# A change to a kernel

A Trainium2 kernel in raw Bass. Each change is traced through the code before it is run; then its result is given, and at the end why.

## The inputs

From the reference program:

~~~python
D_MODEL = 1024
BATCH = 1
SEQ = 256
DEPTH = 2
CHUNK = 64
N_A_LAYERS = DEPTH // 2
N_B_LAYERS = DEPTH - N_A_LAYERS
MIX_WIDTH = D_MODEL
MEM_TOKENS = 256
MEM_HEADS = 4
MEM_WIDTH = D_MODEL // 4
MEM_HEAD_DIM = MEM_WIDTH // MEM_HEADS
A_WIDTH = MIX_WIDTH - MEM_WIDTH
A_HEADS = 4
A_HEAD_DIM = A_WIDTH // A_HEADS
A_CONV = 4
B_HEAD_DIM = 64
B_HEADS = A_WIDTH // B_HEAD_DIM
B_WIDTH = B_HEADS * B_HEAD_DIM
BAND_CHUNKS = 9
BAND = BAND_CHUNKS * CHUNK
KV_PAD = BAND - CHUNK
MAX_REL = 128
REL_SIZE = MAX_REL + CHUNK
D_FF = ((8 * D_MODEL // 3 + 127) // 128) * 128
FFN_CONV = 3
A_IN = 4 * A_WIDTH + 2 * A_HEADS + MEM_WIDTH
B_IN = B_WIDTH + MEM_WIDTH
EPS = 1e-6
GRID_W = 64
CTX_LEN = 256
NA_HEADS = 8
NA_HEAD_DIM = 64
NA_WIDTH = NA_HEADS * NA_HEAD_DIM
NA_KH = 8
NA_KW = 16
HG_HEADS = 4
HG_KEY_DIM = 128
HG_VAL_DIM = 128
HG_KEY = HG_HEADS * HG_KEY_DIM
HG_VAL = HG_HEADS * HG_VAL_DIM
HG_CHUNK = 32
D_FF_2 = 2816
CONV_W = 3
N_EVEN = (DEPTH + 1) // 2
N_ODD = DEPTH // 2
def setup_inputs(seed=0):
    out = dict(first_inputs(seed))
    for name, value in second_inputs(seed + 1).items():
        if name != "x":
            out[name + "_2"] = value
    return out
def setup_inputs(seed=0):
    import zlib
    import numpy as np
    out = dict(_drawn_inputs(seed))
    spreads = {}
    factors = {'a_conv_b': 6.293,
     'ffn_conv_b': 3.687,
     'norm_mix_w_2': 4.556,
     'norm_ffn_w_2': 5.873,
     'na_rpb_2': 8.0,
     'hg_lb_logits_2': 8.0,
     'hg_norm_w_2': 8.0,
     'od_conv_b_2': 64.0,
     'ffn_conv_b_2': 8.0,
     'final_norm_w_2': 8.228}
    for name, (base, spread) in spreads.items():
        noise = np.random.default_rng([zlib.crc32(name.encode()), seed]).standard_normal(out[name].shape)
        drawn = base * np.exp(spread * noise) if base else spread * noise
        out[name] = __import__('jax').numpy.asarray(drawn.astype(out[name].dtype))
    for name, factor in factors.items():
        out[name] = (out[name] * factor).astype(out[name].dtype)
    return out
~~~

## The kernel

This version passes the check below. Parts that the changes do not touch are left out, as marked.

~~~python
import concourse.bass as bass
from concourse import mybir
from contextlib import ExitStack
FP = mybir.dt.float32
FR = mybir.dt.float32r
U32 = mybir.dt.uint32
ACT = mybir.ActivationFunctionType
ALU = mybir.AluOpType
AXX = mybir.AxisListType.X
P = 128
D = 1024
KB = D // P
T = 256
EPS = 1e-6
FF = 2816
NI = FF // 256
# ... lines 17 to 22 left out
HGH = 4
CH = 32
NCH = T // CH
B_BESIDE = """kv_v0 kv_v0 b_q0 b_q0 - kv_k1 kv_k1 - kv_v1 kv_v1 - b_q1 b_q1 - kv_k2 kv_k2 - kv_v2 kv_v2 -
              b_q2 b_q2 - - b_out0 - b_out1 - b_out0 - b_out1 - b_out0 b_out1 b_out0 b_out1""".split()
OUT_PARTS = ((6, 7, 0), (1, 2), (3,), (4,))
A_BESIDE = "a_v0 a_v0 a_v1 a_v1 a_v2 a_v2 a_qk0 a_qk0 a_qk1 a_qk1".split()
# ... lines 30 to 62 left out
        self.unit, self.kind, self.half, self.src = unit, kind, half, src
        self.number, self.banked, self.filled = number, banked, filled
def plan():
    jobs, unit, number, banked, last, ada, seen, split = {}, 0, 0, 0, [], {}, 0, [0]
    for name, units, kind, src in STREAM:
# ... lines 68 to 71 left out
        for u in range(units):
            for half in range(2 if kind.endswith("2") else 1):
                fills = kind not in ("ada", "col", "ffn")
                out.append(Job(unit + u, kind, half, src, number, banked if fills else None, banked))
                number += kind not in ("ada", "col")
                banked += fills
            last.append(number)
            split.append(split[-1] + (kind not in ("ada", "col")))
        jobs[name] = out
        unit += units
    return jobs, unit, last, ada, split
JOBS, NU, LAST, ADA, SPLIT = plan()
JOBS["e_nv0"], JOBS["e_nv1"] = JOBS["e_nv"][:3], JOBS["e_nv"][3:]
# ... lines 85 to 93 left out
def weight_slot(v):
    return SPLIT[v] % SLOTS
def ahead(v):
# ... lines 97 to 102 stand in the diff
    u0, extra = JOBS[name][2].unit - 2, JOBS[name][8].unit - JOBS[name][2].unit - 6
    def unit(i, r):
        return u0 + 3 * i + r + (max(0, min(i, NI - 1) - 2 + (r > 1 and i < NI - 1)) if extra else 0)
    return unit, 3 + extra
def pieces_beside(order):
    out = {}
    for n, name in enumerate(order):
        if name in ("b_out0", "b_out1"):
            j, again = JOBS[name][0], order[:n].count(name)
            out[n] = ("part", (j, OUT_PARTS[again], not again, JOBS["b_out1"][0].unit + 1))
        elif name != "-":
            out[n] = (order[:n].count(name), JOBS[name][0])
    return out
BESIDE_N = {n: (n, JOBS["e_nv1"][0]) for n in range(2)}
BESIDE_N.update({slot: ("part", (JOBS["e_out"][n], blocks, blocks[0] == 4, JOBS["e_out"][1].unit)) for slot, n, blocks in
                 ((4, 0, (4, 5)), (8, 0, (6,)), (12, 0, (7,)), (16, 1, (4, 5)), (18, 1, (6,)))})
E_BEGUN = {n: (4, 5, 6, 7) for n in range(2)}
BESIDE_A, BESIDE_B = pieces_beside(A_BESIDE), pieces_beside(B_BESIDE)
VECS = {}
_at = 0
for _n, _w in [("mix_g", 16), ("ffn_g", 16), ("kv_g", 8), ("fin_g", 8), ("mix_w2", 16), ("ffn_w2", 16),
               ("fin_w2", 8), ("a_conv", 60), ("a_head", 6), ("ffn_conv", 4 * NI * 8), ("od_conv", 32),
               ("ada_b", 96), ("hg_lb", 16), ("hg_w", 4), ("cc", 16), ("gate_b", 8)]:
    VECS[_n] = (_at, _w)
    _at += _w
NVEC = _at
# ... lines 129 to 135 left out
def build(nc, io, out):
    JN = JOBS
    with ExitStack() as ctx:
        def sb(name, shape, dt=FP):
            return ctx.enter_context(nc.sbuf_tensor(name, shape, dt))
        def sem(name):
            return ctx.enter_context(nc.semaphore(name))
# ... lines 143 to 157 left out
        vec = sb("vec", [P, NVEC])
# ... lines 159 to 162 left out
        rs = sb("rs", [P, T])
# ... lines 164 to 168 left out
        h_rs = sb("h_rs", [P, HGH, 2])
# ... lines 170 to 173 left out
        def area(at, *shape):
            n = 1
            for s in shape:
                n *= s
            assert at + n <= arena_floats, (at, n)
            a = arena[:, at:at + n]
            if len(shape) == 1:
                return a
            if len(shape) == 2:
                return a.rearrange("p (a b) -> p a b", b=shape[1])
            return a.rearrange("p (a b c) -> p a b c", b=shape[1], c=shape[2])
# ... lines 185 to 209 left out
        m_y = [m_sq, area(11392, 2, T)]
        a_p = [area(8704 + 256 * i, 256) for i in range(4)]
        a_t = area(9728, 2, 256)
# ... lines 213 to 219 stand in the diff
        def v_halves(n):
            at = v_one[:, :, n * P:n * P + P]
            return bass.AP(tensor=at.tensor, offset=at.offset, ap=[list(at.ap[0]), [MH * P, 2], [P + 64, 2], [1, 64]])
# ... lines 223 to 227 left out
        xt = area(4096, 2, D)
        gate_wide = area(6144, D)
        final_rows = area(7168, D)
        y_part = [area(8704, 512), area(10240, 512)]
        xt_sq = [area(arena_floats - KB * T + 512 * n, 512) for n in range(4)]
        t_rows = t[:].rearrange("p k n -> p (k n)").rearrange("p (a b) -> p a b", b=D)
# ... lines 234 to 261 left out
        od_low = [area(8704, 2, T), area(9216, 2, T)]
# ... lines 263 to 273 left out
        def psum(name):
            return ctx.enter_context(nc.psum_tensor(name, [P, 512], FP))
# ... lines 276 to 291 left out
        def tile(h, qb, q, k, w, v, mix, bufs, bias=None, needs=None):
            pr = (h % 2) * 64
            return dict(w=w, pr=pr, qb=qb, mix=mix + h // 2, bias=bias, v=v, p=bufs[0], needs=needs,
                        t=bufs[1], q=q[pr:pr + 64, h // 2, qb * P:qb * P + P], k=k(slice(pr, pr + 64), h // 2, w))
# ... lines 296 to 300 left out
        def memory_tiles(layer, q, bufs, needs):
            return [tile(h, qb, q, lambda p, c, w: mkv[p, layer, 0, c * T:c * T + w], T,
                         [mkv[:, layer, 1, kb * 256 + h * 64:kb * 256 + h * 64 + 64] for kb in range(2)],
                         6, bufs, needs=needs) for h, qb in paired(4)]
        T_A = memory_tiles(0, qm, (a_p, a_t), "a_qm")
# ... lines 306 to 308 left out
                  band[:, h, P * qb:P * qb + P * (qb + 1)].unsqueeze(1), f"b_q{h // 4}")
             for h, qb in paired(BH)]
        T_N = [tile(h, qb, nq, lambda p, c, w: nk[c][p, 0:w], 512,
# ... lines 312 to 319 stand in the diff
        NARROW = ([Dn[0], Dn[1]], [Dn[2][:, 0:T], Dn[2][:, T:512]], [N0[:, 0:T], Dn[3][:, 0:T]])
        WIDE = ([Dn[0], Dn[1], M0], [Dn[2][:], Dn[3][:]], [N0[:, 0:T]])
        ld = {n: sem(f"ld_{n}") for n in ("x", "vec", "con", "gate", "ctx", "band", "nbias", "hcons", "finw", "crow")}
# ... lines 323 to 325 left out
        raw_used = [sem(f"raw_used{i}") for i in range(RING)]
        unit_hi = sem("unit_hi")
        job_done, job_evac = sem("job_done"), sem("job_evac")
# ... lines 329 to 341 stand in the diff
        SIX = (1, 3, 5, 7)
        GP_SIX = (1, 5, 7)
        def pieces(h):
            b = 3 * (h // 2)
            return (b, b + 1, 0) if h % 2 == 0 else (b + 2, b + 1, 64)
        def evacuated(name):
            j = JOBS[name][0]
            return j.banked
        def stored(name):
            return JOBS[name][-1].banked + 1
# ... lines 352 to 357 left out
        def _(sp):
            for i in range(4):
                c, b2 = slice(512 * i, 512 * i + 512), slice(2 * i, 2 * i + 2)
                if i > 1:
                    sp.dma_start(t[:, b2, :], io["mem"][:, b2, :]).then_inc(ld_mem[i], 16)
                sp.dma_start(raw[0][:, c], io["units"][0][:, c]).then_inc(ld_first[i] if i < 3 else raw_full[0], 16)
            sp.dma_start(x[:], io["x"]).then_inc(ld["x"], 16)
            sp.dma_start(raw[1][:], io["units"][1]).then_inc(raw_full[1], 16)
            sp.dma_start(vec[:], io["vecs"]).then_inc(ld["vec"], 16)
            sp.dma_start(raw[2][:], io["units"][2]).then_inc(raw_full[2], 16)
            sp.dma_start(gw[:], io["gate"]).then_inc(ld["gate"], 16)
            sp.dma_start(con[:], io["cons"]).then_inc(ld["con"], 16)
            sp.dma_start(raw[3][:], io["units"][3]).then_inc(raw_full[3], 16)
            whole = NU // RING
            with sp.Fori(1, whole) as g:
                for r in range(RING):
                    sp.wait_ge(raw_used[r], g)
                    sp.dma_start(raw[r][:], io["units"][bass.ds(RING * g + r, 1)].rearrange("a p n -> (a p) n")) \
                        .then_inc(raw_full[r], 16)
            for v in range(whole * RING, NU):
# ... lines 378 to 385 stand in the diff
        def _(gp):
            def add_squares(stat_number):
                two, done = sq[:, 0:2, :], GP_SIX.index(stat_number)
                for i in (1, 2):
                    gp.wait_ge(R["sq_done"], 4 * stat_number + i + 1)
                    if i == 2:
                        gp.wait_ge(R["sq_pair"], 2 * done + 1)
                    nc.gpsimd.tensor_tensor(two, two, sq[:, 2 * i:2 * i + 2, :], ALU.add).then_inc(R["sq_pair"], 1)
                gp.wait_ge(R["sq_pair"], 2 * done + 2)
                nc.gpsimd.tensor_tensor(sq[:, 0, :], sq[:, 0, :], sq[:, 1, :], ALU.add).then_inc(R["sq_six"], 1)
            nc.gpsimd.memset(ones[:], 1.0).then_inc(R["ones_set"], 1)
            nc.gpsimd.memset(sc[:], 0.0).then_inc(R["sc_clear"], 1)
            nc.gpsimd.memset(hd_hi[:].bitcast(FP), 0.0).then_inc(R["pick_clear"], 1)
            nc.gpsimd.memset(hd_lo[:].bitcast(FP), 0.0).then_inc(R["pick_clear"], 1)
            gp.wait_ge(ld["con"], 16)
            gp.dma_start(c_row, io["crow"]).then_inc(ld["crow"], 16)
            for h in range(MH):
                gp.wait_ge(R["ml_e"], h + 1)
# ... lines 404 to 406 left out
            gp.wait_ge(R["ml_s"], MH)
            gp.dma_start(t[:], io["ctx"]).then_inc(ld["ctx"], 16)
            gp.wait_ge(R["ml_rs"], 1)
            for h in range(2):
                full, half, pr = pieces(h)
                hp = slice(pr, pr + 64)
                if h:
                    gp.wait_ge(R["ml_h"], 2)
                nc.gpsimd.tensor_tensor(m_hm[:, full, :], ao[:, full, :], m_v[:, h, :], ALU.mult).then_inc(R["ml_h"], 1)
                gp.wait_ge(R["ml_h"], 2 * h + 1)
                nc.gpsimd.tensor_tensor(m_hm[hp, half, :], ao[hp, half, :], m_v[hp, h, :], ALU.mult).then_inc(R["ml_h"], 1)
            add_squares(1)
            gp.wait_ge(R["rs_done"], 3)
            gp.dma_start(band, io["band"]).then_inc(ld["band"], 16)
            gp.wait_ge(R["at_o"], len(T_A) + 8)
            gp.dma_start(ctxx, io["ctx"]).then_inc(ld["ctx"], 16)
            gp.wait_ge(R["at_o"], len(T_A) + len(T_B))
            fin_g = vc("fin_g", 0, KB).unsqueeze(2).to_broadcast([P, KB, P])
            nc.gpsimd.tensor_tensor(gain_sq, fin_g, fin_g, ALU.mult).then_inc(R["gain_sq"], 1)
            gp.wait_ge(R["gain_sq"], 1)
            nc.gpsimd.tensor_scalar(gain_sq, gain_sq, EPS, 1.0 / D, ALU.add, ALU.mult).then_inc(R["gain_sq"], 1)
            gp.wait_ge(R["h_lo_done"], KB * 7)
            gp.dma_start(t[:].rearrange("p k n -> p (k n)")[:, 0:1536], io["hcons"]).then_inc(ld["hcons"], 16)
            gp.wait_ge(R["mix_lo_done"], MIX["hg"])
            gp.dma_start(nbias, io["nax"]).then_inc(ld["nbias"], 16)
            add_squares(5)
# ... lines 433 to 438 stand in the diff
            made, stats, applied, copied = [0], [0], [0], [0]
            def hi(v):
                act.wait_ge(raw_full[v % RING], 16 * (v // RING + 1))
# ... lines 442 to 444 left out
            def rows_out():
                name, j = MODS[copied[0]]
                if copied[0] % 4 == 3:
                    act.wait_ge(*used(j.unit))
                    if copied[0] > 3:
                        act.wait_ge(R["ada_turned"], copied[0] // 4)
                    A.activation(ada_row[:], m_rows, ACT.Copy).then_inc(R["ada_out"], 1)
# ... lines 452 to 457 left out
            def jobs(name, after=None):
                for n, j in enumerate(JOBS[name]):
                    upto(ahead(j.unit))
                    if after:
                        if LAST[j.unit] == j.number + 1:
                            upto(ahead(j.unit) + 1)
                        act.wait_ge(job_evac, j.banked + 1)
                        after(n, j)
            def square(src, i):
                A.activation(sq[:, 2 * i:2 * i + 2, :], src[:, 2 * i:2 * i + 2, :], ACT.Square) \
                    .then_inc(R["sq_done"], 1)
            def root(dst=rs[:]):
                stats[0] += 1
                act.wait_ge(R["rv_done"], stats[0])
                A.activation(dst, var[:], ACT.Sqrt).then_inc(R["rs_done"], 1)
# ... lines 473 to 495 left out
            def attention(tl, t0, g0, banks, beside={}, after={}, extra={}):
                pairs = len(tl) // 2
                SB_, PT_, OB = banks
                for s in range(pairs + 3):
                    if s < pairs:
                        for i in (2 * s, 2 * s + 1):
# ... lines 502 to 505 left out
                            A.activation(a["p"][g % 4][:, 0:a["w"]], SB_[g % len(SB_)][:, 0:a["w"]], ACT.Exp,
                                         bias=small[g % 4][:, 0:1], scale=1.0 if a["bias"] is None else -1.0,
# ... lines 508 to 644 left out
            for i in range(4):
                b2, c = slice(2 * i, 2 * i + 2), slice(512 * i, 512 * i + 512)
                act.wait_ge(ld_mem[i], 16)
                A.activation(h_hi[:, b2, T:512], t[:, b2, :], ACT.Copy).then_inc(R["ctx_hi"], 1)
# ... lines 649 to 652 left out
                A.activation(whi[0][:, c], raw[0][:, c], ACT.Copy).then_inc(R["piece_hi"] if i < 3 else unit_hi, 1)
            made[0] = 1
            act.wait_ge(ld["x"], 16)
# ... lines 656 to 658 left out
            for i in range(4):
                c = slice(512 * i, 512 * i + 512)
                A.activation(whi[1][:, c], raw[1][:, c], ACT.Copy).then_inc(R["piece_hi"] if i < 3 else unit_hi, 1)
            made[0] = 2
            act.wait_ge(R["ones_set"], 1)
            A.activation(h_rs[:, 0, 0:1], ones[:, 0:1], ACT.Sqrt)
            upto(2)
            root()
            act.wait_ge(ld["vec"], 16)
            for i in range(4):
# ... lines 669 to 681 stand in the diff
                    .then_inc(R["cc_ready"], 1)
# ... lines 683 to 688 stand in the diff
                A.activation(g_row[0:4, 2, :], g_row[0:4, 2, :], ACT.Exp).then_inc(R["gate_e"], 1)
# ... lines 690 to 697 stand in the diff
                    act.wait_ge(R["row_ready"], 1)
                    A.activation(g_row[0:4, 5, :], g_row[0:4, 5, :], ACT.Exp, scale=-1.0).then_inc(R["em_exp"], 1)
            jobs("a_qk", a_keys)
            def output_gate(n):
                j = JOBS["a_o"][n]
                act.wait_ge(job_evac, j.banked + 1)
# ... lines 704 to 732 left out
            for heads in (slice(0, 3), slice(3, 4)):
                act.wait_ge(R["ml_rv"], heads.stop)
                A.activation(m_v[:, heads, :], m_v[:, heads, :], ACT.Sqrt, scale=float(MD)).then_inc(R["ml_rs"], 1)
# ... lines 736 to 740 left out
            act.wait_ge(ld["ctx"], 16)
# ... lines 742 to 767 left out
            def ctx_hi(k, b):
# ... lines 769 to 887 left out
            def od_rests(j):
                n = WIDE_BANK[j.number]
                for c, b in enumerate(wide_banks(j)):
                    if c == 0:
                        act.wait_ge(R["od_half"], n + 1)
                    else:
                        act.wait_ge(job_done, j.number + 1)
                    if c == 0 and n > 1:
                        act.wait_ge(job_evac, j.banked - 1)
                    A.activation(od_low[n % 2][:, c, :], b[:, 0:T], ACT.Copy).then_inc(R["od_low"], 1)
# ... lines 898 to 920 left out
            def row_square(n):
                act.wait_ge(R["x_ready"], 4 * 3 + n + 1)
                A.activation(xt_sq[n], xt[:, n // 2, 512 * (n % 2):512 * (n % 2) + 512], ACT.Square, scale=1.0 / 32.0,
                             accum_out=h_ss[:, n // 2, n % 2:n % 2 + 1]).then_inc(R["fin_sq"], 1)
            def row_root(tb):
                act.wait_ge(R["fin_rv"], tb + 1)
                A.activation(h_rs[:, tb, 0:1], h_rs[:, tb, 0:1], ACT.Sqrt).then_inc(R["fin_rs"], 1)
            A.activation(h_rs[:, 3, 0:1], ones[:, 0:1], ACT.Sqrt)
            row_square(0)
# ... lines 930 to 935 stand in the diff
        def _(dve):
            V = nc.vector
            steps, made, stats, applied, rounded = [0], [0], [0], [0], [0]
            def step(ins):
                ins.then_inc(dve_step, 1)
                steps[0] = steps[0] + 1
            def sync():
                dve.wait_ge(dve_step, steps[0])
# ... lines 944 to 953 left out
            def bank(j):
                return L[j.banked % 2]
            def jobs(name, evac, after={}, rest_behind=()):
                for n, j in enumerate(JOBS[name]):
                    upto(ahead(j.unit) - (n in rest_behind))
                    dve.wait_ge(job_done, j.number + 1)
                    evac(n, j, bank(j)).then_inc(job_evac, 1)
                    upto(ahead(j.unit))
                    if n in after:
                        after[n]()
            def both(dst, j):
                n = WIDE_BANK[j.number]
                for c, b in enumerate(wide_banks(j)):
                    dve.wait_ge(R["od_low"], 2 * n + c + 1)
# ... lines 968 to 971 left out
            def pair(ap):
                return ap.rearrange("p (a b) -> p a b", b=T)
            def stat(dim=D):
                dve.wait_ge(R["ss_done"], stats[0] + 1)
# ... lines 976 to 978 left out
                V.reciprocal(var[:], var[:]).then_inc(R["rv_done"], 1)
# ... lines 980 to 987 left out
            def apply(g, src=None, dst=None, shift=None, col=0, before=None, to_h=True):
                src = x if src is None else src
# ... lines 990 to 1015 left out
            def over_rows(ap):
                return ap.unsqueeze(1).to_broadcast([P, 2, T])
            def conv(y, src, taps, bias, offsets):
                for n, (w, o) in enumerate(zip(taps, offsets)):
                    for c in range(2):
                        if n == 0:
                            ins = V.tensor_scalar(y[:, c, :], src[:, c, :], w(c), bias(c), ALU.mult, ALU.add)
                        else:
                            a, b = (0, T - o) if o > 0 else (-o, T)
                            d = y[:, c, o:T] if o > 0 else y[:, c, 0:T + o]
                            ins = V.scalar_tensor_tensor(d, src[:, c, a:b], w(c), d, ALU.mult, ALU.add)
                        if n == len(taps) - 1 and c == 1:
                            return ins
                        step(ins)
                    sync()
            def attention(tl, t0, g0, mixbase, banks, beside={}, evac=None, after={}):
# ... lines 1032 to 1046 left out
                                V.tensor_tensor_reduce(b, b, a["bias"], -1.0, 3e38, ALU.add, ALU.min,
                                                       small[g % 4][:, 0:1]).then_inc(R["at_max"], 1)
# ... lines 1049 to 1099 left out
            def ffn(name, f, offsets, gate=None, scaled=True, g=None, early=None, rows=None, looped=None, each_block=None, tail=None):
# ... lines 1101 to 1229 left out
                for n in range(4):
# ... lines 1231 to 1239 left out
                        V.tensor_tensor(dst, dst, part, ALU.add).then_inc(R["x_ready"], 1)
# ... lines 1241 to 1245 left out
                    else:
                        for c in range(2):
# ... lines 1248 to 1250 left out
                            if c:
                                ins.then_inc(R["x_ready"], 1)
# ... lines 1253 to 1255 left out
                if g is not None:
                    dve.wait_ge(R["x_ready"], 4 * f + 4)
                    rows_lo(g, 3)
            CAUSAL3, CENTRED3 = (0, 1, 2), (0, 1, -1)
            for i in range(4):
                b2, c = slice(2 * i, 2 * i + 2), slice(512 * i, 512 * i + 512)
                dve.wait_ge(R["ctx_hi"], i + 1)
                V.tensor_tensor(h_lo[:, b2, 1, :], t[:, b2, :], h_hi[:, b2, T:512].bitcast(FP), ALU.subtract) \
                    .then_inc(R["ctx_lo"], 1)
                if i < 3:
                    dve.wait_ge(R["piece_hi"], i + 1)
                else:
                    dve.wait_ge(unit_hi, 1)
                V.tensor_tensor(wlo[0][:, c], raw[0][:, c], whi[0][:, c].bitcast(FP), ALU.subtract) \
                    .then_inc(R["piece_lo"] if i < 3 else raw_used[0], 1)
            V.memset(m_rows, 0.0).then_inc(R["rows_clear"], 1)
            def to_mkv(layer, which):
                return lambda n, j, b: V.tensor_copy(mkv[:, layer, which, :], b[:])
            def values_piece(i):
                c = slice(512 * i, 512 * i + 512)
                if i < 3:
                    dve.wait_ge(R["piece_hi"], i + 4)
                else:
                    dve.wait_ge(unit_hi, 2)
                V.tensor_tensor(wlo[1][:, c], raw[1][:, c], whi[1][:, c].bitcast(FP), ALU.subtract) \
                    .then_inc(R["piece_lo"] if i < 3 else raw_used[1], 1)
            mk0 = JOBS["mk0"][0]
            dve.wait_ge(job_done, mk0.number + 1)
            to_mkv(0, 0)(0, mk0, bank(mk0)).then_inc(job_evac, 1)
# ... lines 1285 to 1290 left out
            dve.wait_ge(ld["vec"], 16)
            for i in range(4):
                rows_lo(lambda k: vc("mix_g", k), i)
            dve.wait_ge(ld["gate"], 16)
            V.tensor_tensor(gw[:], gw[:], vc("mix_g", 0, KB).unsqueeze(2).to_broadcast([P, KB, 8]), ALU.mult) \
                .then_inc(R["gate_w"], 1)
# ... lines 1297 to 1314 stand in the diff
                V.tensor_copy(ada_row[:], m_rows).then_inc(R["gate_copy"], 1)
                dve.wait_ge(R["pick_clear"], 2)
                for at in (0, 32):
                    step(V.tensor_copy(pick[at:at + 4], ident[at:at + 4, at:at + 4].unsqueeze(2).to_broadcast([4, MH, P])))
            def gate_rows():
                dve.wait_ge(R["gate_T"], 1)
                bias = vc("gate_b", 0, 2)[0:4].unsqueeze(2).to_broadcast([4, 2, T])
                scale = rs[0:4].unsqueeze(1).to_broadcast([4, 2, T])
                step(V.tensor_tensor(g_row[0:4, 0:2, :], M0[0:4, :].rearrange("p (a b) -> p a b", b=T), scale, ALU.mult))
                sync()
                step(V.tensor_tensor(g_row[0:4, 0:2, :], g_row[0:4, 0:2, :], bias, ALU.add))
# ... lines 1326 to 1328 left out
            def gate_scans():
                dve.wait_ge(R["gate_l"], 1)
                sync()
                step(V.tensor_tensor(g4[1], g4[1], g4[2], ALU.subtract))
                sync()
                step(V.tensor_tensor_scan(g4[3], ones[0:4, 0:1].to_broadcast([4, T]), g4[1], 0.0, ALU.mult, ALU.add))
                sync()
                step(V.tensor_tensor(g4[0], g4[0], g4[3], ALU.subtract))
                sync()
                step(V.tensor_tensor_scan(g4[4], g4[0], g4[0], 0.0, ALU.max, ALU.max))
                sync()
                step(V.tensor_tensor(g4[5], g4[3], g4[4], ALU.add))
                sync()
                V.tensor_scalar(g4[4], g4[4], -1.0, None, ALU.mult).then_inc(R["row_ready"], 1)
            def gate_columns():
                dve.wait_ge(R["acol_T"], 1)
                step(V.tensor_copy(g_col.rearrange("p a b -> p (a b)"), M0[:, 0:8]))
                dve.wait_ge(R["em_exp"], 1)
                sync()
                step(V.tensor_scalar(g4[5], g4[5], 1e18, None, ALU.min))
                sync()
                step(V.tensor_copy(pair(rows_two[0:4]), g_row[0:4, 4:6, :]))
                sync()
                V.tensor_tensor(pair(rows_two[32:36]), g_row[0:4, 4:6, :], pair(rows_two[0:4]).bitcast(FP), ALU.subtract) \
                    .then_inc(R["em_ready"], 1)
                V.memset(m_rows, 0.0).then_inc(R["rows_clear"], 1)
            jobs("a_qm", lambda n, j, b: V.scalar_tensor_tensor(qm, pair(b[:]), 0.125, over_rows(rs[:]), ALU.mult, ALU.mult))
# ... lines 1356 to 1359 left out
            def store_av(n):
                def run(b):
                    dst = av[:, :, 256 * n:256 * n + 256]
                    for tb in range(2):
                        ins = V.tensor_scalar(dst[:, tb, :], b[:, tb * T:tb * T + T], rs_col[:, tb:tb + 1], None, ALU.mult)
                        if n % 2 == 0 or tb == 0:
                            step(ins)
                    if n % 2 == 0:
                        half = P if n == 0 else 0
                        sync()
                        ins = V.tensor_copy(v_halves(n), dst[:, :, half:half + P].rearrange("p s (c m) -> p s c m", m=64))
# ... lines 1371 to 1380 stand in the diff
                V.tensor_tensor(ao[:, 2 * n:2 * n + 2, :], pair(bank(j)[:]), over_rows(rs[:]), ALU.mult).then_inc(job_evac, 1)
            upto(JOBS["a_o"][2].unit)
            output_gate(0)
# ... lines 1384 to 1393 left out
            def numerator(h):
                full, half, pr = pieces(h)
                hp, dp = slice(pr, pr + 64), slice(64 - pr, 128 - pr)
# ... lines 1397 to 1405 left out
                V.tensor_tensor(m_sum, m_sq[:, 0, :], m_sq[:, 1, :], ALU.add).then_inc(R["ml_fold"], 1)
# ... lines 1407 to 1438 left out
            def modulation(layer, c0, c1, ready, gains, fin=None):
                at = c0 if layer or c0 < 16 else c0 - 16
                dve.wait_ge(R["ada_turned"], (at + c1 - c0) // 8)
                bias = vc("ada_b", 48 * layer + c0, c1 - c0).unsqueeze(2).to_broadcast([P, c1 - c0, 2])
# ... lines 1443 to 1486 left out
            def store_v(n):
                def run(b):
                    step(V.tensor_scalar(bv[:, 0, 256 * n:256 * n + 256], b[:, 0:T], rs_col[:, 0:1], None, ALU.mult))
                    return V.tensor_scalar(bv[:, 1, 256 * n:256 * n + 256], b[:, T:512], rs_col[:, 1:2], None, ALU.mult)
# ... lines 1491 to 1499 left out
            stores = {}
# ... lines 1501 to 1509 left out
            V.tensor_tensor(lb[:, 1], lg[:, 1], lb[:, 2], ALU.subtract).then_inc(R["lb_in"], 1)
# ... lines 1511 to 1585 left out
            def decays(e):
                d = e % 2
                dve.wait_ge(R["hg_g"], e + 1)
                order = (lambda ap: ap[:, ::-1]) if d else (lambda ap: ap)
# ... lines 1590 to 1594 left out
                end = c3[:, :, 0:1] if d else c3[:, :, CH - 1:CH]
# ... lines 1596 to 1622 left out
                V.tensor_tensor(s_bd[d], s_bd[d], s_fg[d], ALU.mult).then_inc(R["hg_kd"], 1)
# ... lines 1624 to 1756 left out
            for n, j in enumerate(JOBS["o_cu"]):
                upto(j.unit + 2)
                dve.wait_ge(job_done, j.number + 1)
                c_or_u(n, j, bank(j)).then_inc(job_evac, 1)
                dve.wait_ge(job_evac, j.banked + 1)
# ... lines 1762 to 1769 left out
            def row_update(n, done):
# ... lines 1771 to 1777 left out
                V.tensor_tensor(xt[:, n // 2, c], xt[:, n // 2, c], y_part[n % 2], ALU.add).then_inc(R["x_ready"], 1)
            def row_moment(tb):
                dve.wait_ge(R["fin_sq"], 2 * tb + 2)
                step(V.scalar_tensor_tensor(h_rs[:, tb, 0:1], h_ss[:, tb, 0:1], EPS, h_ss[:, tb, 1:2], ALU.add, ALU.add))
                sync()
                V.reciprocal(h_rs[:, tb, 0:1], h_rs[:, tb, 0:1]).then_inc(R["fin_rv"], 1)
            def row_scale(n):
                c = slice(512 * (n % 2), 512 * (n % 2) + 512)
                dve.wait_ge(R["fin_rs"], n // 2 + 1)
                V.scalar_tensor_tensor(t_rows[:, n // 2, c], xt[:, n // 2, c], h_rs[:, n // 2, 0:1], final_rows[:, c],
                                       ALU.mult, ALU.mult).then_inc(R["t_done"], 1)
            def final_rows_out(done):
                dve.wait_ge(R["xt_copied"], 4)
                dve.wait_ge(R["gate_copied"], 2)
                dve.wait_ge(ld["finw"], 16)
                for n in range(3):
# ... lines 1794 to 1802 stand in the diff
        def _(pe):
            mm = nc.tensor.matmul
            stats, h_in = [0], [0]
            def mm3(dst, w, h, start, stop):
# ... lines 1807 to 1809 left out
            def row_cols(src, k, c, n):
                if src == "mix":
                    return [q[:, k, c:c + n] for q in (mix_hi, mix_lo)]
                return [h_hi[:, k, c:c + n], h_lo[:, k, :, :] if n > T else h_lo[:, k, c // T, c % T:c % T + n]]
            def job(j, first=False, h_base=None, mixed=None, parts=(0, 1), order=range(KB), mid=None, begin=True, end=True,
# ... lines 1815 to 1817 left out
                c0, cw = {"lat": (0, T), "lat2": (T, T), "mix": (0, T), "ctx": (T, T), "both": (0, 512)}[j.src]
                if 0 in parts and begin:
                    if ready is None:
                        pe.wait_ge(*used(j.unit))
                    if j.banked >= 2:
                        pe.wait_ge(job_evac, j.banked - 1)
# ... lines 1824 to 1869 left out
            def jobs(name, fresh=False, after={}, mixed=None, order=range(KB), mid=None, begun={}):
                for n, j in enumerate(JOBS[name]):
                    rest = [k for k in order if k not in begun.get(n, ())]
                    job(j, n in begun or n == 0 and (fresh or mixed is not None), h_in[0] if fresh else None, mixed,
                        order=rest, mid=mid, begin=n not in begun)
                    if n == 0 and fresh:
                        h_in[0] += KB
                    if n in after:
                        after[n]()
# ... lines 1879 to 1929 left out
            def attention(tl, t0, g0, mixbase, banks, beside={}, after={}, mixed=None, lead=False, begin=None):
# ... lines 1931 to 2001 left out
            def ffn(name, f, mid=None, behind=sums, token_rows=False, then=None, behind_loop=None):
# ... lines 2003 to 2126 left out
                i, end = NI - 1, unit(NI - 1, 0)
# ... lines 2128 to 2243 left out
            def split_entry(ja, jb):
# ... lines 2245 to 2252 left out
                pe.wait_ge(job_evac, jb.banked - 1)
# ... lines 2254 to 2288 left out
            for e in range(2 * HGH):
                h, d = e // 2, e % 2
                pe.wait_ge(R["hg_kd"], e + 1)
                for tb in range(2):
                    mm(Dn[0][:, tb * P:tb * P + P], s_k[d][:, tb * P:tb * P + P], s_q[d][:, tb * P:tb * P + P],
                       start=True, stop=True)
                for b in range(4):
                    ins = nc.tensor.transpose(Dn[1][:, b * P:b * P + P], s_bd[d][:, b * P:b * P + P], ident)
# ... lines 2297 to 2302 stand in the diff
                if e == 0:
                    pe.wait_ge(R["ada_out"], 3)
                if e % 4 == 0:
                    pe.wait_ge(job_evac, stored("e_hi0" if e == 0 else "e_hi1"))
                for tb in range(2):
                    mm(Dn[1][:, 0:P], s_kt[:, 2 + tb, :], hv[:, 2 + tb, h * P:h * P + P], start=tb == 0,
                       stop=tb == 1)
                for n in range(NCH):
                    tb, r = n // 4, slice(n % 4 * CH, n % 4 * CH + CH)
# ... lines 2312 to 2318 stand in the diff
                    pe.wait_ge(R["hg_sq"], 3 * h)
                if d == 1 and h:
                    pe.wait_ge(R["hg_h"], h)
# ... lines 2322 to 2330 left out
            job(JOBS["e_nq"][0])
            job(JOBS["e_nq"][1], parts=(0,))
            head_turn(HGH - 1, True)
            job(JOBS["e_nq"][1], parts=(1,))
            jobs("e_nv0", after={1: lambda: turn(2)})
# ... lines 2336 to 2342 left out
            pe.wait_ge(R["rows_clear"], 4)
# ... lines 2344 to 2348 left out
            def wide_job(j):
# ... lines 2350 to 2352 left out
                pe.wait_ge(job_evac, j.banked - 1)
                for part, b in enumerate(wide_banks(j)):
# ... lines 2355 to 2360 left out
                    ins.then_inc(job_done if part else R["od_half"], 1)
# ... lines 2362 to 2414 left out
    by_name.update(b_q2=np.stack([bw[2], bo[0], bo[1]]))
# ... lines 2416 to 2442 left out
        "a_conv": taps(a["a_conv_w"][0], a["a_conv_b"][0], (3, 2, 1, 0)),
# ... lines 2444 to 2496 left out
~~~

## The check

Each version is built for the chip and then run in the instruction-level simulator with its race detector on. The run must end, and the outputs must be finite and agree with the reference within bounds. A version can fail by a data race, a semaphore race, a deadlock, NaN or inf, wrong values, a read of memory that it has not written, or a refusal by the build. The simulator fills memory that was never written with NaN and refuses most reads of bytes that still belong to an earlier tile.

## Change 1, to the kernel above

~~~diff
--- before.py
+++ after.py
@@ -97,6 +97,7 @@
     return v + 2 + FILLS.get(v + 2, 0)
 H_BESIDE = [JOBS["e_ff1"], JOBS["e_hg0"] + JOBS["e_hq1"], JOBS["e_fb1"], JOBS["e_hi1"],
             [JOBS["e_hg1"][0], JOBS["e_nk0"][0]], [JOBS["e_nk0"][1]], [JOBS["e_nk1"][0]], [JOBS["e_nk1"][1]]]
+H_EARLY = {5: 1, 6: 2, 7: 1}
 HI_LAST = H_BESIDE.index(JOBS["e_hi1"]) + 2
 LOG_PAIRS = (2, 6)
 def ffn_unit(name):
@@ -213,7 +214,7 @@
         m_hm = aq
         ctx_sq = area(3584, KB, T)
         g_col = area(12432, 2, 4)
-        y_qk = area(13472, 2, T)
+        y_qk = [area(13472, 2, T), area(13984, 2, T)]
         v_one = area(12440, 2, MH * P)
         rows_two = hd_hi[:].rearrange("p a b -> p (a b)")
         pick = hd_lo[:].rearrange("p a b -> p (a b)").rearrange("p (h n) -> p h n", n=P)
@@ -312,8 +313,7 @@
                     [nv[:, kb, h * 64:h * 64 + 64] for kb in range(4)], 0, (n_p, n_t),
                     rpb_and_zeros(h * 6 + 2 - 2 * qb))
                for h, qb in paired(8)]
-        shared = JOBS["e_nv1"][0].banked % 2
-        T_N[0]["needs"], T_N[3 - shared]["needs"], T_N[2 + shared]["needs"] = "e_nq", "e_nv0", "e_nv1"
+        T_N[0]["needs"], T_N[4]["needs"] = "e_nq", "e_nv1"
         FB = {0: [L[0], L[1], Dn[2], Dn[3]], 1: [N0, Dn[1], L[0], L[1]], 2: [L[0], L[1], N0, L[0]]}
         def ffn_bank(i, r):
             return FB[i if isinstance(i, int) and i < 2 else 2][r]
@@ -329,13 +329,13 @@
         out_done = sem("out_done")
         dve_step, act_step = sem("dve_step"), sem("act_step")
         R = {n: sem(n) for n in (
-            "ones_set", "sc_clear", "pick_clear", "ml_fold", "cc_ready", "rows_clear", "ada_out", "ada_turned", "ctx_hi", "ctx_lo", "gate_w", "piece_hi", "piece_lo", "sq_done", "sq_pair", "sq_six", "ss_done", "rv_done", "rs_done", "t_done",
+            "ones_set", "sc_clear", "pick_clear", "ml_fold", "cc_ready", "rows_clear", "ada_out", "ada_turned", "ctx_hi", "ctx_lo", "gate_w", "qk_first", "qk_taps", "piece_hi", "piece_lo", "sq_done", "sq_pair", "sq_six", "ss_done", "rv_done", "rs_done", "t_done",
             "h_hi_done", "h_lo_done", "rs_turn", "ctx_t", "gain_sq", "cx_sq", "cx_fold", "cx_ss", "cx_rv", "cx_rs", "sq_fold", "x_ss", "v1_done", "rs1_done", "x_ready", "mod_ready", "q_silu", "o_sig",
             "gate_parts", "gate_copy", "gate_T", "gate_in", "gate_e", "gate_l", "row_ready", "em_exp", "em_ready",
             "acol_T", "acol_ready", "ml_s", "ml_arg", "ml_e", "ml_mask", "ml_p", "ml_num", "ml_sq", "ml_ss",
             "ml_post", "ml_rv", "ml_rs", "ml_h", "ml_h_late", "mix_hi_done", "mix_lo_done", "ffn_half", "ffn_low", "ffn_free", "ffn_y", "ffn_g", "ffn_tap", "ffn_h", "ffn_act", "hdh_done", "hdl_done", "down_done",
             "at_sc", "at_max", "at_exp", "at_nrm", "at_tp", "at_pt", "at_o", "hgf_sig", "hgq_silu",
-            "c_row_ready", "xt_turned", "xt_copied", "gate_turned", "gate_copied", "od_half", "od_low", "fin_sq", "fin_rv", "fin_rs", "lb_in", "lb_exp", "hg_fg", "hg_g", "hg_b", "hg_bd", "hg_e", "hg_kd", "hg_att", "hg_kdt",
+            "c_row_ready", "xt_turned", "xt_copied", "gate_turned", "gate_copied", "od_half", "od_low", "fin_sq", "first_out", "fin_rv", "fin_rs", "lb_in", "lb_exp", "hg_fg", "hg_g", "hg_b", "hg_bd", "hg_e", "hg_kd", "hg_att", "hg_kdt",
             "hg_am", "hg_u", "hg_st", "hg_o", "hg_sq", "hg_rv", "hg_rs", "hg_sc", "hg_tr", "hg_h", "od_h")}
         MIX = {"memA": 2, "ml": 4, "memB": 6, "B": 12, "hg": 16, "na": 20, "od": 24}
         N_FINAL = 4
@@ -378,8 +378,11 @@
                 sp.wait_ge(*used(v - RING))
                 sp.dma_start(raw[v % RING][:], io["units"][v]).then_inc(raw_full[v % RING], 16)
             for n in range(4):
-                c = slice(512 * (n % 2), 512 * (n % 2) + 512)
-                sp.wait_ge(R["t_done"], KB * N_FINAL + n + 1)
+                c = slice(512 * (1 - n % 2 if n < 2 else n % 2), 512 * (1 - n % 2 if n < 2 else n % 2) + 512)
+                if n == 1:
+                    sp.wait_ge(R["first_out"], 2)
+                else:
+                    sp.wait_ge(R["t_done"], KB * N_FINAL + max(n, 1))
                 sp.dma_start(out[n // 2][:, c], t_rows[:, n // 2, c]).then_inc(out_done, 16)
             sp.wait_ge(out_done, 16 * 4)
         @block.gpsimd
@@ -433,6 +436,9 @@
             gp.wait_ge(R["mix_lo_done"], MIX["od"])
             gp.dma_start(final_rows, io["finw"]).then_inc(ld["finw"], 16)
             add_squares(7)
+            gp.wait_ge(R["x_ready"], 4 * 3 + 1)
+            gp.wait_ge(ld["finw"], 16)
+            nc.gpsimd.tensor_tensor(t_rows[:, 0, 0:512], xt[:, 0, 0:512], final_rows[:, 0:512], ALU.mult)                 .then_inc(R["first_out"], 1)
         @block.scalar
         def _(act):
             A = nc.scalar
@@ -669,13 +675,21 @@
                 rows_hi(lambda k: vc("mix_g", k), i)
             upto(3)
             jobs("mv0")
+            def first_tap_qk(n):
+                at = VECS["a_conv"][0] + 10 * n
+                for c in range(2):
+                    w = at + 5 * c
+                    A.activation(m_y[n % 2][:, c, :], y_qk[n % 2][:, c, :], ACT.Identity, scale=vec[:, w:w + 1],
+                                 bias=vec[:, w + 4:w + 5]).then_inc(R["qk_first"], 1)
             def q_silu(n, j):
+                act.wait_ge(R["qk_taps"], n + 1)
                 dst = (aq if n < 3 else ak)[:, 2 * (n % 3):2 * (n % 3) + 2, :]
                 A.activation(dst, m_y[n % 2], ACT.Silu).then_inc(R["q_silu"], 1)
             def o_sig(n, j):
                 dst = ao[:, 2 * n:2 * n + 2, :]
                 A.activation(dst, dst, ACT.Sigmoid).then_inc(R["o_sig"], 1)
             def first_silu():
+                first_tap_qk(0)
                 act.wait_ge(ld["vec"], 16)
                 act.wait_ge(R["sc_clear"], 1)
                 A.activation(sc[:, :, 6:8], vc("cc", 0, 16).rearrange("p (k n) -> p k n", n=2), ACT.Silu) \
@@ -683,6 +697,9 @@
                 q_silu(0, None)
                 act.wait_ge(ld["crow"], 16)
                 A.activation(c_row, c_row, ACT.Silu).then_inc(R["c_row_ready"], 1)
+            def second_silu():
+                first_tap_qk(1)
+                q_silu(1, None)
             jobs("a_qm")
             def forget_logs():
                 act.wait_ge(R["gate_in"], 1)
@@ -690,8 +707,9 @@
                 act.wait_ge(R["gate_e"], 1)
                 A.activation(g_row[0:4, 2, :], g_row[0:4, 2, :], ACT.Ln, bias=1.0).then_inc(R["gate_l"], 1)
             attention(T_A, 0, 0, NARROW, BESIDE_A,
-                      {JOBS["a_qk0"][0]: first_silu, JOBS["a_qk1"][0]: lambda: q_silu(1, None)}, {6: forget_logs})
+                      {JOBS["a_qk0"][0]: first_silu, JOBS["a_qk1"][0]: second_silu}, {6: forget_logs})
             def a_keys(n, j):
+                first_tap_qk(n + 2)
                 q_silu(n + 2, j)
                 if n == 1:
                     upto(JOBS["a_qk"][2].unit + 2)
@@ -930,6 +948,10 @@
             row_square(1)
             row_square(2)
             row_root(0)
+            act.wait_ge(R["first_out"], 1)
+            act.wait_ge(R["fin_rs"], 1)
+            A.activation(t_rows[:, 0, 0:512], t_rows[:, 0, 0:512], ACT.Identity, scale=h_rs[:, 0, 0:1]) \
+                .then_inc(R["first_out"], 1)
             row_square(3)
             row_root(1)
         @block.vector
@@ -1297,18 +1319,26 @@
             upto(3)
             jobs("mv0", to_mkv(0, 1))
             dve.wait_ge(R["rs_done"], stats[0])
-            def qk_conv(n, j, b):
-                if n >= 2:
-                    dve.wait_ge(R["q_silu"], n - 1)
-                at = VECS["a_conv"][0] + 10 * n
-                if n:
-                    prior = JOBS[f"a_qk{n - 1}"][0] if n < 3 else JOBS["a_qk"][n - 3]
-                    dve.wait_ge(job_evac, prior.banked + 1)
-                step(V.tensor_tensor(y_qk, pair(b[:]), over_rows(rs[:]), ALU.mult))
-                sync()
-                return conv(m_y[n % 2], y_qk,
-                            [(lambda c, o=o: vec[:, at + 5 * c + o:at + 5 * c + o + 1]) for o in range(4)],
-                            lambda c: vec[:, at + 5 * c + 4:at + 5 * c + 5], (0, 1, 2, 3))
+            def qk_job(n):
+                return JOBS[f"a_qk{n}"][0] if n < 2 else JOBS["a_qk"][n - 2]
+            def qk_scaled(n, b):
+                if n > 1:
+                    dve.wait_ge(R["qk_taps"], n - 1)
+                return V.tensor_tensor(y_qk[n % 2], pair(b[:]), over_rows(rs[:]), ALU.mult)
+            def qk_taps(n):
+                at, y, src = VECS["a_conv"][0] + 10 * n, m_y[n % 2], y_qk[n % 2]
+                dve.wait_ge(job_evac, qk_job(n).banked + 1)
+                dve.wait_ge(R["qk_first"], 2 * n + 2)
+                for o in (1, 2, 3):
+                    for c in range(2):
+                        ins = V.scalar_tensor_tensor(y[:, c, o:T], src[:, c, 0:T - o], vec[:, at + 5 * c + o:at + 5 * c + o + 1],
+                                                     y[:, c, o:T], ALU.mult, ALU.add)
+                        if o == 3 and c == 1:
+                            ins.then_inc(R["qk_taps"], 1)
+                        else:
+                            step(ins)
+                    if o < 3:
+                        sync()
             g4 = [g_row[0:4, i, :] for i in range(6)]
             def gate_copy():
                 dve.wait_ge(R["gate_parts"], 1)
@@ -1371,10 +1401,18 @@
                     return ins
                 return run
             stores = {JOBS[f"a_v{n}"][0]: store_av(n) for n in range(3)}
-            stores.update({JOBS[f"a_qk{n}"][0]: (lambda b, n=n: qk_conv(n, None, b)) for n in range(2)})
-            attention(T_A, 0, 0, 0, NARROW, BESIDE_A, stores, {2: gate_copy, 5: gate_rows})
-            gate_scans()
-            jobs("a_qk", lambda n, j, b: qk_conv(n + 2, j, b), {2: gate_columns}, rest_behind=(3,))
+            stores.update({JOBS[f"a_qk{n}"][0]: (lambda b, n=n: qk_scaled(n, b)) for n in range(2)})
+            attention(T_A, 0, 0, 0, NARROW, BESIDE_A, stores,
+                      {2: gate_copy, 5: gate_rows, 7: lambda: qk_taps(0), 9: lambda: qk_taps(1)})
+            def behind_taps(n):
+                def run():
+                    qk_taps(n + 2)
+                    if n == 0:
+                        gate_scans()
+                    if n == 2:
+                        gate_columns()
+                return run
+            jobs("a_qk", lambda n, j, b: qk_scaled(n + 2, b), {n: behind_taps(n) for n in range(4)}, rest_behind=(3,))
             def output_gate(n):
                 j = JOBS["a_o"][n]
                 dve.wait_ge(job_done, j.number + 1)
@@ -1794,9 +1832,9 @@
                     row_update(n, done)
                 row_moment(0)
                 row_update(3, done)
-                row_scale(0)
+                row_scale(1)
                 row_moment(1)
-                for n in (1, 2, 3):
+                for n in (2, 3):
                     row_scale(n)
             ffn("ffn3", 3, CENTRED3, early=lambda: modulation(1, 40, 48, 5, []), rows=final_rows_out)
         @block.tensor
@@ -2297,6 +2335,8 @@
                 ins.then_inc(R["hg_att"], 1)
                 if len(H_BESIDE[e]) == 2:
                     job(H_BESIDE[e][0])
+                if e in H_EARLY:
+                    job(H_BESIDE[e][-1], True, order=range(H_EARLY[e]), end=False)
                 if d == 1 and h:
                     head_turn(h - 1, False)
                 pe.wait_ge(R["hg_kdt"], e + 1)
@@ -2312,7 +2352,10 @@
                     ins = mm(chunk_sum(n), s_kt[r, tb, :], hv[r, tb, h * P:h * P + P], start=True, stop=True,
                              skip_group_check=True)
                 ins.then_inc(R["hg_u"], 1)
-                job(H_BESIDE[e][-1])
+                if e in H_EARLY:
+                    job(H_BESIDE[e][-1], True, order=range(H_EARLY[e], KB), begin=False)
+                else:
+                    job(H_BESIDE[e][-1])
                 pe.wait_ge(R["hg_am"], e + 1)
                 pe.wait_ge(R["hg_st"], e + 1)
                 if d == 0 and h:
~~~

### Trace

1. Hunks in order.
   - `H_EARLY = {5: 1, 6: 2, 7: 1}` is new.
   - `y_qk` becomes two areas, the new one at floats 13984..14496.
   - `T_N` loses the `e_nv0` need, and the `e_nv1` need moves to tile 4.
   - Semaphores `qk_first`, `qk_taps`, `first_out` are added.
   - SP changes the order and waits of the output stores.
   - GpSimd gets a product into `t_rows[:, 0, 0:512]`.
   - ACT gets `first_tap_qk`, `second_silu`, a wait in `q_silu`, and a scaled copy in the tail.
   - DVE splits `qk_conv` into `qk_scaled` and `qk_taps`, moves `gate_scans`, and drops `row_scale(0)`.
   - PE splits the jobs beside e = 5, 6, 7.

2. Does the split of a projection job lose a partial sum? For e=5, `job(H_BESIDE[e][-1], True, order=range(1), end=False)` does block 0, and `order=range(1, 8), begin=False` does the rest. For e=6 the split is 0..1 and 2..7. For e=7 it is 0 and 1..7. Each block is taken once. Two column groups in one bank could lose bits, because the Trainium skill's PSUM page says a first matmul clears the whole bank on its quadrants. The flags sit in left-out lines of `job`. The existing `jobs` also passes `first` true with `begin=False` and a shortened `order` for begun jobs, so the interface has that form. Its start rule cannot be read here.

3. What stands between the halves? There is `head_turn(h - 1, False)`, the `hg_kdt` wait, the product into `Dn[1][:, 0:P]` and the chunk sums. Projections use `L[j.banked % 2]`. Before the `e_nv0` jobs, `e_nq[1]` part 0, `head_turn` and part 1 already alternate, which shows a turn amid an open job. The chunk sums were still unread when the whole job ran before, so they were already live beside the job's bank. The bank is free by `pe.wait_ge(job_evac, j.banked - 1)`, which runs when `begin` is true.

4. Can the earlier start block the head loop? For e=5 the bank wait covers the job two before it, `e_hg1[0]`, issued early in e=4. For e=6 it covers `e_nk0[0]`, and for e=7 `e_nk0[1]`. In the `jobs` helpers weights are prepared to `ahead(v)`, at least two units forward. None of these names the current `hg_kdt`. The DVE and ACT placements inside the loop are left out; no cycle appears in print.

5. Does `T_N` read values too early? The removed need concerned the first three value jobs. Job four of `e_nv` runs in slots 0 and 1, and its bank wait already requires the second value job evacuated. Tile 4 then waits for `e_nv1`; evacuations are counted in order, so that wait covers `e_nv0`. Pair 2's scores occur at s=2, and the product for pair 0 follows scores, exponent, normalisation and transpose. `WIDE` names `Dn[0], Dn[1], M0` for scores, and value jobs use `L`. The exact position of the product is left out, but the printed pipeline depth agrees with coverage.

6. The convolution for n=0: `qk_scaled(0)` writes `y_qk[0]` and raises `job_evac`. ACT reads it after that evacuation, where it formerly read `m_y`. It writes both halves of `m_y[0]` and raises `qk_first` to 2. `qk_taps(0)` waits for its own `job_evac` and for 2. Offsets 1, 2, 3 use weights at +1, +2, +3, and ACT uses scale +0 and bias +4, the same sum as before. The two halves are disjoint, and `sync()` separates offsets 1, 2 and 3. The last instruction raises `qk_taps` to 1, on which `q_silu(0)` waits.

7. Middle and last trips. n=2: `qk_scaled` waits `qk_taps >= 1`, which follows both ACT's and DVE's reads of `y_qk[0]`. ACT overwrites `m_y[0]` after its own `q_silu(0)`, whose read is covered by `first_tap_qk(1)`'s `qk_first`, on which `qk_taps(1)` waits, and by ACT's wait for `qk_taps` 2 in `q_silu(1)`; DVE's earlier writes were seen through `qk_taps`. `qk_first` reaches 6. n=5: scaling waits 4, taps wait for 12, and `q_silu(5)` waits for 6. Each counter has one producing engine, so no increments can be exchanged. The `vec` load was already awaited by ACT before `rows_hi`, so the tap standing above the second wait reads valid bytes.

8. Do keys 7 and 9 run in DVE's attention? `T_A` has 8 tiles, so s runs 0..5. If the dictionary were keyed by s, neither tap would run and `q_silu(0)` would hang. `A_BESIDE` has ten slots: `a_qk0` at 6, 7 and `a_qk1` at 8, 9. The keys equal the finishing slots exactly, which fits a slot index. The loop body is left out. The new DVE wait on ACT also depends on ACT not needing a later DVE maximum before its tap; that order is unprinted.

9. Moved gate work. `gate_scans` now follows `qk_taps(2)`, and `gate_columns` follows `qk_taps(4)`. The scans still precede job 1 of `a_qk`. DVE needs `job_done` for `a_qk[0]` before them, and from ACT `qk_first` 6 and `gate_l` 1. ACT's n=0 call needs `qk_taps >= 3`, issued before the scans, so its later `row_ready` wait can be met. The PE position of the `acol_T` work is left out.

10. Is the new area at 13984 free? `v_one` ends at 12440 + 1024 = 13464, and the old `y_qk` ends at 13984. The pieces adjoin without overlap. `area` asserts the bound; `arena_floats` and some other areas are left out.

11. Final rows. DVE's first scale is now `row_scale(1)`, giving `t_done` +1; `row_scale(2)` and `(3)` give +2 and +3. SP n=0 stores columns 512..1023 after +1. n=1 stores 0..511 after `first_out >= 2`. n=2 waits +2, and n=3 waits +3. All four quarters go out once, after their writer.

12. The first quarter: GpSimd waits `x_ready >= 13`, raised by `row_update(0)`, and for `finw`. It multiplies SBUF operands only and raises `first_out` to 1. ACT waits for 1 and for its own `fin_rs`, scales in place by `h_rs[:, 0, 0:1]`, and raises it to 2. The product equals the former one up to rounding order. Would it overwrite live `t`? DVE's final row update comes after the last feed-forward work consumed the normalised input, and nobody else writes that quarter. ACT's wait does not block DVE: `row_update(3)` needs no later ACT instruction in print, and `row_scale(1)` needs only `row_root(0)`, which is earlier.

13. Weighing: the printed counts, parities and store order all close. The riskiest new accesses are ACT's write and DVE's in-place taps on `m_y`, closed by `qk_first >= 2n+2` and `qk_taps >= n+1`. What remains is the slot order in attention, which would appear as a hang, and the start flags of the split jobs, which would appear as wrong values. No printed line leads to either, so a pass is forecast.

Verdict before the run: it passes the check (chance of passing: 76 in 100).

### Result

The version passed the check.

## Why change 1 passed

A near version was refused by the build:

~~~text
ValueError: I-187: Engine Pool is invalid for TensorScalarPtr instruction. Must be DVE. A scalar_tensor_tensor runs only on the Vector engine (DVE), and the compiler refuses the program. Use nc.vector.scalar_tensor_tensor
  line 2534, in kernel: build(nc, io, out)
  line 388, in build: @block.gpsimd
  line 442, in _: nc.gpsimd.scalar_tensor_tensor(t_rows[:, 0, 0:512], xt[:, 0, 0:512], h_rs[:, 0, 0:1], final_rows[:, 0:512],
~~~

From that version to this one:

~~~diff
--- before.py
+++ after.py
@@ -381,5 +381,5 @@
                 c = slice(512 * (1 - n % 2 if n < 2 else n % 2), 512 * (1 - n % 2 if n < 2 else n % 2) + 512)
                 if n == 1:
-                    sp.wait_ge(R["first_out"], 1)
+                    sp.wait_ge(R["first_out"], 2)
                 else:
                     sp.wait_ge(R["t_done"], KB * N_FINAL + max(n, 1))
@@ -438,8 +438,6 @@
             add_squares(7)
             gp.wait_ge(R["x_ready"], 4 * 3 + 1)
-            gp.wait_ge(R["fin_rs"], 1)
             gp.wait_ge(ld["finw"], 16)
-            nc.gpsimd.scalar_tensor_tensor(t_rows[:, 0, 0:512], xt[:, 0, 0:512], h_rs[:, 0, 0:1], final_rows[:, 0:512],
-                                           ALU.mult, ALU.mult).then_inc(R["first_out"], 1)
+            nc.gpsimd.tensor_tensor(t_rows[:, 0, 0:512], xt[:, 0, 0:512], final_rows[:, 0:512], ALU.mult)                 .then_inc(R["first_out"], 1)
         @block.scalar
         def _(act):
@@ -951,4 +949,8 @@
             row_square(2)
             row_root(0)
+            act.wait_ge(R["first_out"], 1)
+            act.wait_ge(R["fin_rs"], 1)
+            A.activation(t_rows[:, 0, 0:512], t_rows[:, 0, 0:512], ACT.Identity, scale=h_rs[:, 0, 0:1]) \
+                .then_inc(R["first_out"], 1)
             row_square(3)
             row_root(1)
~~~

The run passed, and the near version shows where the final rows could break. There GpSimd issued `nc.gpsimd.scalar_tensor_tensor(...)` on `t_rows[:, 0, 0:512]`. The build refused it: "Engine Pool is invalid for TensorScalarPtr instruction. Must be DVE". That rule comes from the message.

The passing version splits the work. GpSimd performs `nc.gpsimd.tensor_tensor(...)`, multiplying `xt` by `final_rows`. ACT then scales the same 512 columns in place with `scale=h_rs[:, 0, 0:1]`. Apart from rounding order, the product is the same.

The split creates a half-finished state that needs ordering. GpSimd waits for `x_ready` 13 and `ld["finw"]` before raising `first_out` to 1. ACT waits for that value, and also for `fin_rs` 1. The second wait matters although ACT wrote the root itself, because the value becomes a scale operand; the Trainium skill's Vector engine page reports stale reads for a ScalarE accumulator output used as the next operation's `scale`.

ACT's completion raises `first_out` to 2. SP waits for 2, so it cannot store the unscaled product; the near version's threshold of 1 would permit that here (not run). The two increments cannot exchange places, since ACT's scaling starts only after GpSimd's increment.

On a chip. No chip run of this version is shown, and a pass in the simulator leaves that open.

The trace in hindsight. The forecast was right. Step 12 decided the tail: it follows `first_out` from 1 to 2 and notes that ACT waits "for its own `fin_rs`"; step 11 pairs each store with its writer. Step 12 tests memory legality with "SBUF operands only" but never asks whether Pool may run the opcode, which is what separated the near version. Steps 2, 3, 5, 8, 9 and 10 rest partly on left-out lines: the start flags, the pipeline position, the meaning of keys 7 and 9, the `acol_T` work and the arena. The pass settles, for the simulator, that the taps run and the split jobs give acceptable values.

To carry over. When a fused operation moves from DVE to GpSimd, check that Pool may run that instruction as well as that its operands are in SBUF. If it is then split over two engines, check that the reader waits for the last increment, not the first.
